# A change to a kernel

A Trainium2 kernel in Tile. Each change is traced through the code before it is run; then its result is given, and at the end why.

## The inputs

From the reference program:

~~~python
D_MODEL = 2048
BATCH = 1
SEQ = 512
DEPTH = 1
D_MIX = D_MODEL
D_FF = 4 * D_MODEL
CONV_W = 4
CHUNK = 64
EPS = 1e-6
ROPE_BASE = 10000.0
RWKV_LN_EPS = 64e-5
GDN_HEADS = 4
GDN_DK = D_MIX // 16
GDN_DV = D_MIX // 16
GDN_QK = GDN_HEADS * GDN_DK
GDN_V = GDN_HEADS * GDN_DV
GDN_PW = 2 * GDN_QK + 2 * GDN_V + 2 * GDN_HEADS
RET_HEADS = 4
RET_DV = D_MIX // 16
RET_DK = RET_DV // 2
RET_QK = RET_HEADS * RET_DK
RET_V = RET_HEADS * RET_DV
RET_PW = 2 * RET_QK + 2 * RET_V
M2_HEADS = 8
M2_HEADDIM = D_MIX // 32
M2_GROUPS = 2
M2_STATE = 128
M2_W = M2_HEADS * M2_HEADDIM
M2_BC = M2_GROUPS * M2_STATE
M2_PW = 2 * M2_W + 2 * M2_BC + M2_HEADS
RW_HEADS = 8
RW_N = D_MIX // 32
RW_W = RW_HEADS * RW_N
RW_W_LORA = 32
RW_A_LORA = 32
RW_G_LORA = 96
RW_PW = 3 * RW_W + RW_W_LORA + RW_A_LORA + RW_G_LORA
P_TOTAL = GDN_PW + RET_PW + M2_PW + RW_PW
kernel_name = 'hybrid_parallel_heads_block'
_first_inputs = setup_inputs
_narrow_inputs = setup_inputs
~~~

The reference program's inputs, by name, type and shape:

~~~text
x: float32 [1, 512, 2048]
norm1_w: float32 [1, 2048]
w_in: float32 [1, 2048, 6832]
gdn_conv_w: float32 [1, 4, 1536]
gdn_a_log: float32 [1, 4]
gdn_dt_bias: float32 [1, 4]
gdn_norm_w: float32 [1, 128]
ret_norm_w: float32 [1, 512]
m2_conv_w: float32 [1, 4, 1024]
m2_conv_b: float32 [1, 1024]
m2_a_log: float32 [1, 8]
m2_dt_bias: float32 [1, 8]
m2_d: float32 [1, 8]
m2_norm_w: float32 [1, 512]
rw_mu: float32 [1, 1696]
rw_w0: float32 [1, 512]
rw_w_up: float32 [1, 32, 512]
rw_a0: float32 [1, 512]
rw_a_up: float32 [1, 32, 512]
rw_g_up: float32 [1, 96, 512]
rw_k_k: float32 [1, 512]
rw_k_a: float32 [1, 512]
rw_r_k: float32 [1, 8, 64]
rw_ln_w: float32 [1, 512]
rw_ln_b: float32 [1, 512]
w_out: float32 [1, 2048, 2048]
norm2_w: float32 [1, 2048]
w_ffn_up: float32 [1, 2048, 8192]
w_ffn_down: float32 [1, 8192, 2048]
final_norm_w: float32 [2048]
~~~

## The kernel

This version passes the check below. Parts that the changes do not touch are left out, as marked.

~~~python
import math
from contextlib import ExitStack
import numpy as np
import concourse.bass as bass
import concourse.tile as tile
from concourse import mybir
from concourse._compat import with_exitstack
F32 = mybir.dt.float32
F32R = mybir.dt.float32r
AF = mybir.ActivationFunctionType
ALU = mybir.AluOpType
AX = mybir.AxisListType
PSUM = bass.MemoryType.PSUM
T = 512
D = 2048
DFF = 8192
EPS = 1e-6
RW_EPS = 64e-5
DECAY_C = 0.5 * math.exp(-0.5)
GDN0, RET0, M20, RW0 = 0, 2056, 3592, 5136
ORDER = [("D", 0), ("A", 0), ("D", 1), ("A", 1), ("D", 2), ("A", 2), ("D", 3), ("A", 3),
         ("C", 0), ("C", 1), ("B", 0), ("B", 1)]
QUANTUM = 4
# ... lines 24 to 40 left out
BLOCKS = _blocks()
PART = "--" + "".join(k * {"D": 3, "A": 4, "C": 6, "B": 6}[k] for k, _ in ORDER)
NBLK = len(BLOCKS)
_P = {}
_np = 0
for _n, _w in [("mu0", 1), ("mu1", 1), ("mu", 12), ("gconv", 48), ("mconv", 32), ("mconvb", 8),
               ("w0", 4), ("a0", 4), ("kk", 4), ("ka", 4), ("rk", 4), ("lnw", 4), ("lnb", 4),
               ("gnw", 1), ("rnw", 4), ("mnw", 4), ("alog", 12), ("dtb", 12), ("md", 8)]:
    _P[_n] = (_np, _w)
    _np += _w
NPAR = _np
_C = {}
# ... lines 53 to 59 left out
NCON = _nc
_L = ["reset", "dmask", "cos", "sin"]
# ... lines 62 to 64 left out
    def put(n, a):
        if n in _L:
            wide[_L.index(n)] = a
            return
        o, w = _C[n]
        c[:, o:o + w] = np.broadcast_to(a, (128, w)) if np.ndim(a) < 2 else a
# ... lines 71 to 84 left out
    def level(r, n, b):
        cc = np.arange(n)[None, :]
        return (r // (2 * b) == cc // (2 * b)) & (r % (2 * b) >= b) & (cc % (2 * b) < b)
# ... lines 88 to 107 left out
def _params(x):
    c = np.zeros((128, NPAR), np.float32)
    def put(n, a, k=0):
        o, _ = _P[n]
        a = np.asarray(a)
        if a.ndim == 1:
            a = a[:, None]
        c[:a.shape[0], o + k:o + k + a.shape[1]] = a
    mu = x["rw_mu"][0]
    put("mu0", np.concatenate([mu[1600:1696], mu[1568:1600]]))
    put("mu1", mu[1536:1568])
    put("mu", mu[:1536].reshape(12, 128).T)
    put("gconv", x["gdn_conv_w"][0].reshape(4, 12, 128).transpose(2, 1, 0).reshape(128, 48))
    put("mconv", x["m2_conv_w"][0].reshape(4, 8, 128).transpose(2, 1, 0).reshape(128, 32))
    put("mconvb", x["m2_conv_b"][0].reshape(8, 128).T)
    for n, k in [("w0", "rw_w0"), ("a0", "rw_a0"), ("kk", "rw_k_k"), ("ka", "rw_k_a"), ("rk", "rw_r_k"),
                 ("lnw", "rw_ln_w"), ("lnb", "rw_ln_b"), ("rnw", "ret_norm_w"), ("mnw", "m2_norm_w")]:
        put(n, x[k][0].reshape(4, 128).T)
    put("gnw", x["gdn_norm_w"][0])
    put("alog", np.broadcast_to(np.concatenate([x["gdn_a_log"][0], x["m2_a_log"][0]]), (128, 12)))
    put("dtb", np.broadcast_to(np.concatenate([x["gdn_dt_bias"][0], x["m2_dt_bias"][0]]), (128, 12)))
    put("md", np.broadcast_to(x["m2_d"][0], (128, 8)))
    return c
def _arrays(x):
# ... lines 132 to 148 left out
    return {
# ... lines 150 to 155 left out
        "lora": lora,
        "params": _params(x),
        "consts": _consts()[0],
        "wide": _consts()[1],
# ... lines 160 to 163 left out
def tile_trunk(ctx: ExitStack, tc: tile.TileContext, ins, out, dbg=None, parts="DACBOF"):
    nc = tc.nc
    V, A, PE, G = nc.vector, nc.scalar, nc.tensor, nc.gpsimd
    pool = lambda name, bufs, **kw: ctx.enter_context(tc.tile_pool(name=name, bufs=bufs, **kw))
    cp = pool("c", 1)
    pa = pool("a", 8)
    pw = pool("w", 3)
    pd = pool("d", 1, space=bass.MemoryType.DRAM)
    mix = ExitStack()
    ps = mix.enter_context(tc.tile_pool(name="s", bufs=1))
    pp = pool("pp", 2, space=PSUM)
    pm = pool("pm", 6, space=PSUM)
    NS, NM = 26, 6
    S = lambda n="s", dt=F32: ps.tile([128, 512], dt, tag="s", name=n, bufs=NS)
    M = lambda n="m": ps.tile([128, 1024], F32, tag="m", name=n, bufs=NM)
    BK = lambda n="bk": pm.tile([128, 512], F32, tag="bk", name=n)
    small = lambda n, w: ps.tile([128, w], F32, tag=f"q{w}", name=n, bufs=6)
    E128 = lambda n: ps.tile([128, 128], F32, tag="e", name=n, bufs=8)
    E8 = lambda n: E128(n).rearrange("p (c j) -> p c j", c=8)
    def keep_o(m, o):
        o_tiles[m] = pd.tile([128, 512], F32, tag=f"o{m}", name=f"o{m}")
        nc.sync.dma_start(o_tiles[m], o)
        debug(f"o{m}", o)
    con = cp.tile([128, NCON], F32, name="con")
    par = cp.tile([128, NPAR], F32, name="par")
    wide = {}
    def C(n, a=0, w=None):
        if n in _L:
            if n not in wide:
                wide[n] = S(n)
                nc.scalar.dma_start(wide[n], ins["wide"][_L.index(n)])
            return wide[n][:, a:a + (w or 512)]
        return con[:, _C[n][0] + a:_C[n][0] + a + (w or _C[n][1])]
    Pm = lambda n, a=0, w=1: par[:, _P[n][0] + a:_P[n][0] + a + w]
    ident = C("ident")
    def bc(ap, shape):
        return ap.broadcast_to(shape)
    def debug(name, ap):
        if dbg is not None and name in dbg:
            nc.sync.dma_start(dbg[name], ap)
    seq = []
    use = [b for b in range(NBLK) if b < 2 or PART[b] in parts]
    seq += [(ins["win"][b, q], 8 * len(BLOCKS[b])) for b in use for q in range(2)]
    if "O" in parts:
        seq += [(ins["wout"][n, q], 1024) for n in range(4) for q in (6, 7, 0, 1)]
        seq += 2 * [(ins["wout"][n, q], 1024) for n in range(4) for q in (4, 5, 2, 3)]
    if "F" in parts:
        def up(g, fs=range(4)):
            return [(ins["wup"][4 * g + f, q], 1024) for f in fs for q in range(2)]
        def down(g):
            return [(ins["wdn"][2 * g + q, n], 1024) for n in range(4) for q in range(2)]
        seq += up(0, (0, 1)) + up(0)
        for g in range(16):
            if g < 15:
                seq += up(g + 1)
            seq += down(g)
    raws, halves = {}, {}
    st = {"l": 0, "s": 0, "n": 0}
    def halves_of(i, w):
        if 2 <= i < 4:
            return S("wh", F32R), S("wl", F32R)
        if i >= len(seq) - 8 and "F" in parts:
            both = AT("wd").rearrange("p a t -> p (a t)")
            return both[:, :1024], both[:, 1024:]
        return [pw.tile([128, 1024], F32R, tag=t, name=t, bufs=3) for t in ("hi", "lo")]
    def ahead(more=0, by=V):
        while True:
            if st["s"] < min(st["l"], st["n"] + 2 + more):
                r, w = raws.pop(st["s"])
                h, l = halves_of(st["s"], w)
                A.copy(h[:, :w], r[:, :w])
                by.tensor_tensor(l[:, :w], r[:, :w], h[:, :w].bitcast(F32), op=ALU.subtract)
                halves[st["s"]] = (h, l)
                st["s"] += 1
            elif st["l"] < min(len(seq), st["n"] + 3 + more):
                ap, w = seq[st["l"]]
                r = pw.tile([128, 1024], F32, tag="raw", name="raw", bufs=2)
                nc.sync.dma_start(r[:, :w], ap[:, :w])
                raws[st["l"]] = (r, w)
                st["l"] += 1
            else:
                return
    def weights(more=0):
        ahead(more)
        w = halves.pop(st["n"])
        st["n"] += 1
        return w
    def split(dst_h, dst_l, src):
        A.copy(dst_h, src)
        V.tensor_tensor(dst_l, src, dst_h.bitcast(F32), op=ALU.subtract)
    mhalf = cp.tile([128, 16], F32, name="mhalf")
    phalf = cp.tile([128, 16], F32, name="phalf")
    G.memset(mhalf, -0.5)
    G.memset(phalf, 0.5)
    warm = small("warm", 2)
    A.activation(warm, mhalf[:, 0:2], AF.Tanh)
    EN = mybir.EngineType
    order = tc.manual_schedule(engines={EN.PE, EN.SP})
    order.__enter__()
    xt = {}
    def load_x(t):
        xt[t] = [S(f"x{t}_{i}") for i in range(4)]
        for i in range(4):
            nc.sync.dma_start(xt[t][i], ins["x"][128 * t:128 * t + 128, 512 * i:512 * i + 512])
    rows = [S(f"row{i}")[0:1] for i in range(4)]
    for i in range(4):
        nc.scalar.dma_start(rows[i], ins["norms"][0:1, 512 * i:512 * i + 512])
    load_x(0)
    nc.scalar.dma_start(con[:, 0:128], ins["consts"][:, 0:128])
    one = cp.tile([1, 128], F32, name="one")
    G.memset(one, 1.0)
    load_x(1)
    def row_bc(i):
        bk = BK()
        PE.matmul(bk, one, rows[i], start=True, stop=True)
        r = S(f"nw{i}")
        V.tensor_copy(r, bk)
        return r
    def rsqrt(dst, src, n):
        G.tensor_tensor(dst, src, mhalf[:, :n], op=ALU.pow)
    def squares(ss, src, i):
        A.activation(S("junk"), src, AF.Square, accum_out=ss[:, i:i + 1])
    def mean_rsqrt(src, ss=None):
        s1 = small("s1", 2)
        if ss is None:
            ss = small("ss", 4)
            for i in range(4):
                squares(ss, src[i], i)
        V.tensor_reduce(s1[:, 0:1], ss, axis=AX.X, op=ALU.add)
        V.tensor_scalar(s1[:, 0:1], s1[:, 0:1], 1.0 / D, EPS, op0=ALU.mult, op1=ALU.add)
        rsqrt(s1[:, 1:2], s1[:, 0:1], 1)
        return s1[:, 1:2]
    def norm_i(src, rs, row, dst, i):
        V.scalar_tensor_tensor(dst[i], src[i], rs, row[i], op0=ALU.mult, op1=ALU.mult)
    def norm(src, rs, row, dst):
        for i in range(4):
            norm_i(src, rs, row, dst, i)
    def norm_T(xn, ah, al, t, parts=range(4)):
        for i in parts:
            bk = BK()
            for k in range(4):
                PE.transpose(bk[:, 128 * k:128 * k + 128], xn[i][:, 128 * k:128 * k + 128], ident)
            c = slice(128 * t, 128 * t + 128)
            split(ah[i][:, :, c], al[i][:, :, c], bk.rearrange("p (k t) -> p k t", k=4))
    AT = lambda n: pa.tile([128, 4, 512], F32R, tag="a", name=n)
    ahi = [AT(f"ah{i}") for i in range(4)]
    alo = [AT(f"al{i}") for i in range(4)]
    nrow = [row_bc(i) for i in range(4)]
    rs0 = mean_rsqrt(xt[0])
    ahead(by=G)
    load_x(2)
    rs1 = mean_rsqrt(xt[1])
    norm(xt[0], rs0, nrow, xt[0])
    norm_T(xt[0], ahi, alo, 0)
    norm(xt[1], rs1, nrow, xt[1])
    load_x(3)
    ahead(2)
    nc.sync.dma_start(par, ins["params"])
    nc.sync.dma_start(con[:, 128:], ins["consts"][:, 128:])
    lora = M("lora")
    nc.sync.dma_start(lora, ins["lora"])
    norm_T(xt[1], ahi, alo, 1)
    norm(xt[2], mean_rsqrt(xt[2]), nrow, xt[2])
    hb = cp.tile([128, 8], F32, name="hb")
    A.mul(hb[:, 0:4], Pm("w0", 0, 4), 0.5)
    A.mul(hb[:, 4:8], Pm("a0", 0, 4), 0.5)
    omu = cp.tile([128, 14], F32, name="omu")
    V.tensor_scalar(omu, Pm("mu0", 0, 14), -1.0, 1.0, op0=ALU.mult, op1=ALU.add)
    oka = cp.tile([128, 4], F32, name="oka")
    V.tensor_scalar(oka, Pm("ka", 0, 4), -1.0, 1.0, op0=ALU.mult, op1=ALU.add)
    hn = cp.tile([128, 9], F32, name="hn")
    A.mul(hn[:, 0:5], Pm("gnw", 0, 5), 0.5)
    hmd = cp.tile([128, 8], F32, name="hmd")
    A.mul(hmd, Pm("md", 0, 8), 0.5)
    blk = [0]
    def proj():
        w = len(BLOCKS[use[blk[0]]])
        blk[0] += 1
        acc = pp.tile([128, 512], F32, tag="pp", name="acc")
        n = 0
        for q in range(2):
            h, l = weights()
            for k in range(8):
                kk = 8 * q + k
                wh, wl = h[:, w * k:w * k + w], l[:, w * k:w * k + w]
                rh, rl = ahi[kk // 4][:, kk % 4], alo[kk // 4][:, kk % 4]
                for a, b in ((wh, rh), (wh, rl), (wl, rh)):
                    PE.matmul(acc[:w], a, b, start=n == 0, stop=n == 47)
                    n += 1
                    if n % QUANTUM == 0 and n < 48:
                        yield "Q"
        ahead()
        yield "Q"
        return acc
    def lora_proj():
        wts = [weights(more=2) for _ in range(4)]
        accs = [pp.tile([128, 512], F32, tag="pp", name="acc") for _ in range(2)]
        for th in range(2):
            ts = slice(256 * th, 256 * th + 256)
            for b in range(2):
                w, n = len(BLOCKS[b]), 0
                for kk in range(16):
                    h, l = wts[2 * b + kk // 8]
                    k = kk % 8
                    wh, wl = h[:, w * k:w * k + w], l[:, w * k:w * k + w]
                    rh, rl = ahi[kk // 4][:, kk % 4, ts], alo[kk // 4][:, kk % 4, ts]
                    for x, y in ((wh, rh), (wh, rl), (wl, rh)):
                        PE.matmul(accs[b][:w, ts], x, y, start=n == 0, stop=n == 47)
                        n += 1
                if th == 0:
                    if b == 0:
                        norm(xt[3], mean_rsqrt(xt[3]), nrow, xt[3])
                    norm_T(xt[2 + b], ahi, alo, 2 + b)
                yield "Q"
        ahead()
        blk[0] += 2
        return accs
    o_tiles = {}
    def shift(acc, mu, om, rows=slice(0, 128), dst=None):
        m = dst if dst is not None else S("mix")
        A.activation(m[rows], acc[rows], AF.Copy, scale=om[rows])
        V.scalar_tensor_tensor(m[rows, 1:512], acc[rows, 0:511], mu[rows], m[rows, 1:512], op0=ALU.mult, op1=ALU.add)
        return m
    keep = cp.tile([128, 4, 60], F32, name="keep")
    lx = {}
    def lora_blocks():
        b0, b1 = yield from lora_proj()
        m0 = S("m0")
        shift(b0, Pm("mu0"), omu[:, 0:1], dst=m0)
        A.activation(m0[:96], m0[:96], AF.Tanh, scale=0.5)
        V.tensor_scalar(m0[:96], m0[:96], 0.5, 0.5, op0=ALU.mult, op1=ALU.add)
        lx["m0"] = m0
        m1 = S("m1")
        shift(b1, Pm("mu1"), omu[:, 1:2], rows=slice(0, 32), dst=m1)
        A.activation(m1[:32], m1[:32], AF.Tanh)
        A.copy(m1[32:48], b1[32:48])
        lx["m1"] = m1
        yield "P"
        yield 6
        bk = BK()
        for c in range(4):
            PE.transpose(bk[:, 16 * c:16 * c + 16], m1[32:48, 128 * c:128 * c + 128], ident[32:48, 32:48])
        b3 = bk[:, 0:64].rearrange("p (c k) -> p c k", c=4)
        beta, dt, la = keep[:, :, 0:4], keep[:, :, 4:16], keep[:, :, 16:28]
        A.activation(beta, b3[:, :, 0:4], AF.Tanh, scale=0.5)
        V.tensor_scalar(beta, beta, 0.5, 0.5, op0=ALU.mult, op1=ALU.add)
        u = ps.tile([128, 6, 48], F32, tag="u6", name="u", bufs=1)
        v = lambda i: u[:, i].rearrange("p (c k) -> p c k", c=4)
        V.tensor_tensor(v(0), b3[:, :, 4:16], bc(Pm("dtb", 0, 12).unsqueeze(1), (128, 4, 12)), op=ALU.add)
        A.activation(u[:, 1], u[:, 0], AF.Abs)
        A.activation(u[:, 1], u[:, 1], AF.Exp, scale=-1.0)
        V.tensor_scalar(u[:, 2], u[:, 1], 2.0, None, op0=ALU.add)
        V.reciprocal(u[:, 2], u[:, 2])
        V.tensor_tensor(u[:, 2], u[:, 2], u[:, 1], op=ALU.mult)
        V.tensor_tensor(u[:, 3], u[:, 2], u[:, 2], op=ALU.mult)
        V.tensor_scalar(u[:, 4], u[:, 3], 2.0 / 19, None, op0=ALU.mult)
        for k in range(8, 0, -1):
            V.scalar_tensor_tensor(u[:, 4], u[:, 4], 2.0 / (2 * k + 1), u[:, 3], op0=ALU.add, op1=ALU.mult)
        V.scalar_tensor_tensor(u[:, 4], u[:, 4], 2.0, u[:, 2], op0=ALU.add, op1=ALU.mult)
        V.tensor_scalar(u[:, 5], u[:, 0], 0.0, None, op0=ALU.max)
        V.tensor_tensor(dt, v(4), v(5), op=ALU.add)
        ea = small("ea", 12)
        A.activation(ea, Pm("alog", 0, 12), AF.Exp)
        V.scalar_tensor_tensor(la, dt, -1.0, bc(ea.unsqueeze(1), (128, 4, 12)), op0=ALU.mult, op1=ALU.mult)
        lx["beta"], lx["dt"], lx["la"] = beta, dt, la
        yield 12
        lc = small("lc", 48)
        V.tensor_copy(lc.rearrange("p (c k) -> p c k", c=4), la)
        bk = BK()
        for i, m in enumerate(("uincl", "mgt", "ones")):
            PE.matmul(bk[:, 48 * i:48 * i + 48], C(m), lc, start=True, stop=True)
        ex = cp.tile([128, 3, 4, 12], F32, name="ex")
        A.activation(ex.rearrange("p a c k -> p (a c k)"), bk[:, 0:144], AF.Exp)
        lx["eg"], lx["etail"], lx["etot"] = ex[:, 0], ex[:, 1], ex[:, 2]
    def inverse_base(LT16, cnt):
        XT16 = E8("XT16")[:, :cnt]
        V.tensor_copy(XT16, bc(C("i16").unsqueeze(1), (128, cnt, 16)))
        for i in range(15, 0, -1):
            xi, tm = E8("xi")[:, :cnt], E8("xm")[:, :cnt]
            w = slice(i, 16)
            V.stream_shuffle(xi[:, :, w], XT16[:, :, w], [(p // 16) * 16 + i for p in range(32)])
            V.tensor_tensor(tm[:, :, w], xi[:, :, w], bc(LT16[:, :, i:i + 1], (128, cnt, 16 - i)), op=ALU.mult)
            V.tensor_tensor(XT16[:, :, w], XT16[:, :, w], tm[:, :, w], op=ALU.subtract)
            yield 1
        return XT16
    def rwkv(j):
        v3 = lambda q: q.rearrange("p (c t) -> p c t", c=8)
        half = (slice(0, 64), slice(64, 128))
        cols = slice(128 * j, 128 * j + 128)
        m0, m1 = lx["m0"], lx["m1"]
        r = shift((yield from proj()), Pm("mu", j), omu[:, 2 + j:3 + j])
        bk = BK()
        PE.matmul(bk, lora[0:32, 512 + 128 * j:640 + 128 * j], m1[0:32], start=True, stop=True)
        sw = S("sw")
        A.activation(sw, bk, AF.Tanh, scale=0.5, bias=hb[:, j:j + 1])
        V.tensor_scalar(sw, sw, 1.0, None, op0=ALU.add)
        cs = S("cs")
        V.tensor_tensor_scan(cs, C("reset"), sw, 0.0, ALU.mult, ALU.add)
        gn = v3(S("gn"))
        A.activation(gn, v3(cs), AF.Exp, scale=-DECAY_C)
        gi = S("gi")
        A.activation(gi, cs, AF.Exp, scale=DECAY_C)
        gc = small("gc", 8)
        V.tensor_copy(gc, gn[:, :, 63])
        k = shift((yield from proj()), Pm("mu", 4 + j), omu[:, 6 + j:7 + j])
        bk = BK()
        PE.matmul(bk, lora[96:128, cols], m0[96:128], start=True, stop=True)
        a = S("a")
        A.activation(a, bk, AF.Tanh, scale=0.5, bias=hb[:, 4 + j:5 + j])
        V.tensor_scalar(a, a, 0.5, 0.5, op0=ALU.mult, op1=ALU.add)
        kr = S("kr")
        V.tensor_scalar(kr, k, Pm("kk", j), None, op0=ALU.mult)
        sq = S("sq")
        A.activation(sq, kr, AF.Square)
        kp = S("kp")
        V.tensor_scalar(kp, a, Pm("ka", j), oka[:, j:j + 1], op0=ALU.mult, op1=ALU.add)
        V.tensor_tensor(kp, kp, k, op=ALU.mult)
        v = shift((yield from proj()), Pm("mu", 8 + j), omu[:, 10 + j:11 + j])
        yield "P"
        bk = BK()
# ... lines 484 to 488 left out
        V.tensor_reduce(n2, v3(nd), axis=AX.X, op=ALU.add)
        V.tensor_scalar(n2, n2, EPS, None, op0=ALU.add)
        V.reciprocal(n2, n2)
        V.tensor_scalar(nn2, n2, -1.0, None, op0=ALU.mult)
        rk = S("rk")
        V.scalar_tensor_tensor(rk, r, Pm("rk", j), kp, op0=ALU.mult, op1=ALU.mult)
        AR = M("AR").rearrange("p (c x t) -> p c x t", c=8, x=2)
        KB = M("KB").rearrange("p (c x t) -> p c x t", c=8, x=2)
# ... lines 497 to 499 left out
        V.tensor_tensor(kr, kr, a, op=ALU.mult)
# ... lines 501 to 505 left out
        VX = [v3(S("VX0")), v3(S("VX1"))]
# ... lines 507 to 517 left out
        V.tensor_tensor(bv, bk, v, op=ALU.mult)
        yield 4
        KT = []
        for h in range(2):
# ... lines 522 to 525 left out
            A.copy(kt, v3(bk))
            KT.append(kt)
            yield 1
        Ph = []
        for h in range(2):
            p = M("Ph").rearrange("p (c x t) -> p c x t", c=8, x=2)
            for q in range(2):
# ... lines 533 to 539 left out
                yield 1
            Ph.append(p)
        rb = (half[1], half[0])
        cm = S("cm")
# ... lines 544 to 552 left out
        XT = v3(S("XT"))
# ... lines 554 to 556 left out
        def quad(fn_l, fn_r):
            bk = v3(BK())
            for c in range(8):
                for h in range(2):
                    PE.matmul(bk[rb[h], c], fn_l(h, c), fn_r(h, c), start=True, stop=True)
            return bk
        X = v3(S("X"))
        A.copy(X, quad(lambda h, c: XT[rb[h], c], lambda h, c: C("i2")[rb[h]]))
        yield 2
        for lv in range(2):
            bk = quad(lambda h, c: Ph[h][rb[h], c, 0], lambda h, c: X[rb[h], c])
            U = v3(S("U"))
# ... lines 569 to 577 left out
        Y = v3(S("Y"))
        Sx = None
        for c in range(8):
            Z = E128("Z")[:, 0:64]
# ... lines 582 to 616 left out
        V.tensor_reduce(mu8, Y, axis=AX.X, op=ALU.add)
        V.tensor_scalar(mu8, mu8, 1.0 / 64, None, op0=ALU.mult)
        V.tensor_tensor(Y, Y, bc(mu8.unsqueeze(2), (128, 8, 64)), op=ALU.subtract)
# ... lines 620 to 622 left out
        V.tensor_reduce(va, sq, axis=AX.X, op=ALU.add)
        V.tensor_scalar(va, va, 1.0 / 64, RW_EPS, op0=ALU.mult, op1=ALU.add)
        rs = small("rs", 8)
        rsqrt(rs, va, 8)
        V.tensor_tensor(Y, Y, bc(rs.unsqueeze(2), (128, 8, 64)), op=ALU.mult)
        bg = BK()
        PE.matmul(bg, lora[0:96, cols], m0[0:96], start=True, stop=True)
# ... lines 630 to 637 left out
        o = S("oD")
        V.scalar_tensor_tensor(o, bk, Pm("lnw", j), bv, op0=ALU.mult, op1=ALU.add)
        V.scalar_tensor_tensor(o, o, Pm("lnb", j), g, op0=ALU.add, op1=ALU.mult)
        keep_o(12 + j, o)
    def conv(acc, wname, blkno, bias=None):
        o = S("cv")
        w = lambda i: Pm(wname, 4 * blkno + i)
        if bias is None:
            A.activation(o, acc, AF.Copy, scale=w(3))
        else:
            A.activation(o, acc, AF.Identity, scale=w(3), bias=bias)
        for s in (1, 2, 3):
            V.scalar_tensor_tensor(o[:, s:512], acc[:, 0:512 - s], w(3 - s), o[:, s:512], op0=ALU.mult, op1=ALU.add)
        return o
    def silu2(dst, x):
        th = S("th")
        A.activation(th, x, AF.Tanh, scale=0.5)
        V.scalar_tensor_tensor(dst, th.rearrange("p (c t) -> p c t", c=4), 1.0, x.rearrange("p (c t) -> p c t", c=4),
                               op0=ALU.add, op1=ALU.mult)
    def q4(ap):
        return ap.rearrange("p (c t) -> p c t", c=4)
    def decays(k):
        lam = q4(S("lam"))
        V.tensor_tensor(lam, bc(C("mgt").unsqueeze(1), (128, 4, 128)), bc(lx["la"][:, :, k:k + 1], (128, 4, 128)), op=ALU.mult)
        return lam
    def decayT(lam):
        bk = BK()
        for c in range(4):
            PE.matmul(bk[:, 128 * c:128 * c + 128], lam[:, c], C("uincl"), start=True, stop=True)
        e = S("e")
        A.activation(e, bk, AF.Exp)
        return q4(e)
    def gdn(h):
        KQ = M("KQ").rearrange("p (c x t) -> p c x t", c=4, x=2)
# ... lines 672 to 684 left out
        def four_T(src):
            bk = q4(BK())
            for c in range(4):
                PE.transpose(bk[:, c], src(c), ident)
            return bk
        def sums(bk, ss):
            jk = q4(S("jk"))
            A.activation(jk, bk, AF.Square)
            V.tensor_reduce(ss, jk, axis=AX.X, op=ALU.add)
# ... lines 694 to 701 left out
        V.tensor_scalar(rk, rk, 0.5, None, op0=ALU.mult)
        V.tensor_tensor(gs, gs, bc(E.unsqueeze(2), (128, 4, 128)), op=ALU.mult)
# ... lines 704 to 708 left out
        LT, QT = q4(S("LT")), q4(S("QT"))
# ... lines 710 to 727 left out
        XT = q4(S("XT"))
# ... lines 729 to 731 left out
        def four(fn_l, fn_r):
            bk = q4(BK())
            for c in range(4):
                PE.matmul(bk[:, c], fn_l(c), fn_r(c), start=True, stop=True)
            return bk
        X = q4(S("X"))
        A.copy(X, four_T(lambda c: XT[:, c]))
        yield 2
        for lv in range(3):
            bk = four(lambda c: LT[:, c], lambda c: X[:, c])
            U = q4(S("U"))
# ... lines 743 to 751 left out
        O = q4(S("O"))
        Sx = None
        for c in range(4):
            if Sx is None:
                R = vs[:, c]
            else:
                zb = BK("zb")
                PE.matmul(zb[:, :128], KQ[:, c, 0], Sx, start=True, stop=True)
                R = E128("R")
# ... lines 761 to 789 left out
        A.activation(sq, O, AF.Square)
        va, rs = small("va", 4), small("rs", 4)
        V.tensor_reduce(va, sq, axis=AX.X, op=ALU.add)
        V.scalar_tensor_tensor(va, va, 1.0 / 128, eq, op0=ALU.mult, op1=ALU.add)
        rsqrt(rs, va, 4)
        V.tensor_tensor(O, O, bc(rs.unsqueeze(2), (128, 4, 128)), op=ALU.mult)
        yield 6
        bk = four_T(lambda c: O[:, c])
        o = S("oA")
        V.scalar_tensor_tensor(q4(o), bk, hn[:, 0:1], q4(zg), op0=ALU.mult, op1=ALU.mult)
        keep_o(h, o)
    def tposes(dst, src, engine=None):
        bk = q4(BK())
        for c in range(4):
            PE.transpose(bk[:, c], src[:, 128 * c:128 * c + 128], ident)
        if dst is not None:
            A.copy(dst, bk)
        return bk
    def ssd(g):
        h4 = lambda ap: ap.rearrange("p c (h v) -> p c h v", h=4)
        B2, C2 = S("B2"), S("C2")
        lam = decays(4 + 4 * g)
        silu2(q4(B2), conv((yield from proj()), "mconv", 4 + g, Pm("mconvb", 4 + g)))
        Mh = [decayT(lam)]
        lam = decays(5 + 4 * g)
        silu2(q4(C2), conv((yield from proj()), "mconv", 6 + g, Pm("mconvb", 6 + g)))
        Bt = q4(S("Bt"))
        tposes(Bt, B2)
        Mh.append(decayT(lam))
        lam = decays(6 + 4 * g)
        x2 = M("x2").rearrange("p (c y) -> p c y", c=4)
        xc = S("xc")
        silu2(q4(xc), conv((yield from proj()), "mconv", 2 * g, Pm("mconvb", 2 * g)))
        bk = q4(BK())
        for c in range(4):
# ... lines 825 to 827 left out
        V.tensor_tensor(cb, bk, bc(C("uincl").unsqueeze(1), (128, 4, 128)), op=ALU.mult)
        Mh.append(decayT(lam))
        lam = decays(7 + 4 * g)
        xc1 = S("xc1")
        silu2(q4(xc1), conv((yield from proj()), "mconv", 2 * g + 1, Pm("mconvb", 2 * g + 1)))
        tposes(x2[:, :, 0:128], xc)
        Mh.append(decayT(lam))
        for hh in range(4):
            V.tensor_tensor(Mh[hh], Mh[hh], cb, op=ALU.mult)
# ... lines 837 to 840 left out
        dt8 = ps.tile([128, 4, 4], F32, tag="dt8", name="dt8", bufs=2)
        V.tensor_scalar(dt8, lx["dt"][:, :, 4 + 4 * g:8 + 4 * g], 0.125, None, op0=ALU.mult)
        xd = M("xd").rearrange("p (c y) -> p c y", c=4)
        V.tensor_tensor(h4(xd), h4(x2), bc(dt8.unsqueeze(3), (128, 4, 4, 64)), op=ALU.mult)
# ... lines 845 to 858 left out
        V.tensor_tensor(h4(xd), h4(xd), bc(lx["etail"][:, :, 4 + 4 * g:8 + 4 * g].unsqueeze(3), (128, 4, 4, 64)), op=ALU.mult)
        V.tensor_tensor(h4(x2), h4(x2), bc(hmd[:, 4 * g:4 * g + 4].unsqueeze(1).unsqueeze(3), (128, 4, 4, 64)), op=ALU.mult)
        V.tensor_tensor(y, y, x2, op=ALU.add)
        yield 3
        H = None
        for c in range(4):
            if H is not None:
                qb = BK("qb")
                PE.matmul(qb[:, 0:256], C2[:, 128 * c:128 * c + 128], H, start=True, stop=True)
                oi = ps.tile([128, 256], F32, tag="oi2", name="oi2", bufs=2)
# ... lines 869 to 871 left out
            if c < 3:
                sb = BK("sb")
                PE.matmul(sb[:, 0:256], Bt[:, c], xd[:, c], start=True, stop=True)
                Hn = ps.tile([128, 256], F32, tag="H", name="H", bufs=2)
# ... lines 876 to 881 left out
                H = Hn
                yield 2
        V.tensor_tensor(y, y, zs, op=ALU.mult)
        va, rs = small("va", 4), small("rs", 4)
        for c in range(4):
            sq = S("sq")
            A.activation(sq[:, 0:256], y[:, c], AF.Square, accum_out=va[:, c:c + 1])
        V.tensor_scalar(va, va, 1.0 / 256, 4 * EPS, op0=ALU.mult, op1=ALU.add)
        rsqrt(rs, va, 4)
        V.tensor_tensor(y, y, bc(rs.unsqueeze(2), (128, 4, 256)), op=ALU.mult)
        yield 7
        for b in range(2):
# ... lines 894 to 896 left out
            o = S("oC")
            A.activation(q4(o), bk, AF.Copy, scale=Pm("mnw", 2 * g + b))
            keep_o(8 + 2 * g + b, o)
            yield 1
    def ret(j):
        swap = [i ^ 1 for i in range(32)]
        def rot(acc):
            q = S("rq")
            A.copy(q, acc)
            r = S("rr")
            V.tensor_tensor(r, q, C("cos"), op=ALU.mult)
            V.stream_shuffle(q, q, swap)
            V.tensor_tensor(q, q, C("sin"), op=ALU.mult)
            V.tensor_tensor(r, r, q, op=ALU.add)
            return r
# ... lines 912 to 914 left out
        V.tensor_tensor(qd, qr, bc(C("qdec", 128 * j, 128).unsqueeze(1), (128, 4, 128)), op=ALU.mult)
        kf = rot((yield from proj()))
        kr = q4(kf)
        v0, v1 = S("rv0"), S("rv1")
        A.copy(v0, (yield from proj()))
        kd = S("kd").rearrange("p (c h d) -> p c h d", c=4, h=2)
        bk = tposes(None, kf)
        V.tensor_tensor(kd, bk.rearrange("p c (h d) -> p c h d", h=2),
                        bc(C("kdec", 2 * j, 2).unsqueeze(1).unsqueeze(3), (128, 4, 2, 64)), op=ALU.mult)
        vt = [q4(S("vt0")), q4(S("vt1"))]
        PT = [q4(S("PT0")), q4(S("PT1"))]
        def scores(hh):
            bk = q4(BK())
            for c in range(4):
                PE.matmul(bk[:, c], kr[half[hh], c], qr[half[hh], c], start=True, stop=True)
            V.tensor_tensor(PT[hh], bk, bc(C("dmask", 128 * (2 * j + hh), 128).unsqueeze(1), (128, 4, 128)), op=ALU.mult)
        A.copy(v1, (yield from proj()))
        tposes(vt[0], v0)
        scores(0)
        zg = [S("zg0"), S("zg1")]
        silu2(q4(zg[0]), (yield from proj()))
        tposes(vt[1], v1)
        scores(1)
        sb = q4(BK("sb"))
        R = q4(S("R"))
        for hh in range(2):
            for c in range(3):
                PE.matmul(sb[half[hh], c], kd[:, c, hh], vt[hh][:, c], start=True, stop=True)
        V.tensor_copy(R[:, 0], sb[:, 0])
        for c in (1, 2):
            V.scalar_tensor_tensor(R[:, c], R[:, c - 1], C("rdec", j, 1), sb[:, c], op0=ALU.mult, op1=ALU.add)
        silu2(q4(zg[1]), (yield from proj()))
        yield "P"
        ocs = []
        for hh in range(2):
            ob = q4(BK("ob"))
            for c in range(4):
                PE.matmul(ob[:, c], PT[hh][:, c], vt[hh][:, c], start=True, stop=c == 0)
                if c > 0:
                    PE.matmul(ob[:, c], qd[half[hh], c], R[half[hh], c - 1], start=False, stop=True)
            mu4, va, rs = small("mu4", 4), small("va", 4), small("rs", 4)
            V.tensor_reduce(mu4, ob, axis=AX.X, op=ALU.add)
            V.tensor_scalar(mu4, mu4, 1.0 / 128, None, op0=ALU.mult)
            oc = q4(S("oc"))
            V.tensor_tensor(oc, ob, bc(mu4.unsqueeze(2), (128, 4, 128)), op=ALU.subtract)
            sq = q4(S("sq"))
            A.activation(sq, oc, AF.Square)
            V.tensor_reduce(va, sq, axis=AX.X, op=ALU.add)
            V.tensor_scalar(va, va, 1.0 / 128, EPS, op0=ALU.mult, op1=ALU.add)
            rsqrt(rs, va, 4)
            V.tensor_tensor(oc, oc, bc(rs.unsqueeze(2), (128, 4, 128)), op=ALU.mult)
            ocs.append(oc)
            yield 3
        yield 6
        for hh in range(2):
            bk = q4(BK())
            for c in range(4):
                PE.transpose(bk[:, c], ocs[hh][:, c], ident)
            o = S("oB")
            V.scalar_tensor_tensor(q4(o), bk, hn[:, 1 + 2 * j + hh:2 + 2 * j + hh], q4(zg[hh]), op0=ALU.mult, op1=ALU.mult)
            keep_o(4 + 2 * j + hh, o)
    units = {"D": rwkv, "A": gdn, "C": ssd, "B": ret}
    active = []
    def tick():
        for a in list(active):
            a[1] -= 1
            while a[1] <= 0:
                w = next(a[0], None)
                if w is None:
                    active.remove(a)
                    break
                a[1] = w
    def run(gen):
        for v in gen:
            if v == "P":
                active.append([gen, 1])
                return
            tick()
    def og_load(g):
        ol = []
        for i in range(4):
            ol.append(S("ol"))
            nc.scalar.dma_start(ol[i], o_tiles[4 * g + i])
        return ol
    run(lora_blocks())
    order.__exit__(None, None, None)
    order = tc.manual_schedule(engines={EN.PE})
    order.__enter__()
    ols = {}
    for kind, j in ORDER:
        if (kind, j) == ORDER[-1] and "O" in parts:
            ols = {g: og_load(g) for g in (3, 0)}
        if kind in parts:
            run(units[kind](j))
    if "O" not in parts:
        while active:
            tick()
        order.__exit__(None, None, None)
        mix.close()
        return
    groups = {}
    def og(g, ol):
        hi, lo = AT(f"oh{g}"), AT(f"ol{g}")
        groups[g] = [(hi[:, i], lo[:, i]) for i in range(4)]
        for i in range(4):
            split(*groups[g][i], ol[i])
    def wout(accs, order, ts=range(4)):
        last = len(order) * 2 - 1
        for qi in range(len(order) * 2):
            h, l = weights()
            grp = groups[order[qi // 2]]
            for acc, t in zip(accs, ts):
                tt = slice(128 * t, 128 * t + 128)
                for k in range(2):
                    gh, gl = grp[2 * (qi % 2) + k]
                    ws = slice(512 * k, 512 * k + 512)
                    PE.matmul(acc, gh[:, tt], h[:, ws], start=qi == 0 and k == 0, stop=False)
                    PE.matmul(acc, gh[:, tt], l[:, ws], start=False, stop=False)
                    PE.matmul(acc, gl[:, tt], h[:, ws], start=False, stop=qi == last and k == 1)
                yield "Q"
    def wout_add(accs, n, ts=range(4)):
        for acc, t in zip(accs, ts):
            V.tensor_tensor(ht[t][n], ht[t][n], acc, op=ALU.add)
    for g in (3, 0):
        og(g, ols[g])
    accs = [BK("wo") for _ in range(4)]
    for _ in wout(accs, (3, 0)):
        tick()
    while active:
        tick()
    order.__exit__(None, None, None)
    mix.close()
    pf = ctx.enter_context(tc.tile_pool(name="f", bufs=1, reuse_waits="tile"))
    S = lambda n="s", dt=F32: pf.tile([128, 512], dt, tag="s", name=n, bufs=32)
    small = lambda n, w: pf.tile([128, w], F32, tag=f"q{w}", name=n, bufs=6)
    ht = [[S(f"h{t}_{n}") for n in range(4)] for t in range(4)]
    HT = lambda n: pf.tile([128, 512], F32R, tag="h1", name=n, bufs=16)
    def load_h(n, t):
        nc.sync.dma_start(ht[t][n], ins["x"][128 * t:128 * t + 128, 512 * n:512 * n + 512])
    nrow2 = [S(f"n2w{i}") for i in range(4)]
    todo = []
    def step():
        if todo:
            next(todo[0], None) is None and todo.pop(0)
    def bring():
        for t in range(4):
            load_h(1, t)
            yield 1
        for g in (2, 1):
            groups[g] = [(HT("obh"), HT("obl")) for _ in range(4)]
            ol = []
            for i in range(4):
                ol.append(S("ol"))
                nc.sync.dma_start(ol[i], o_tiles[4 * g + i])
                if i:
                    split(*groups[g][i - 1], ol[i - 1])
                yield 1
            split(*groups[g][3], ol[3])
        for n in (2, 3):
            for t in range(4):
                load_h(n, t)
                yield 1
        for i in range(4):
            nc.sync.dma_start(nrow2[i], ins["norms"][1:2, 512 * i:512 * i + 512].broadcast_to([128, 512]))
            yield 1
    for t in range(4):
        load_h(0, t)
    wout_add(accs, 0)
    todo.append(bring())
    for n in range(1, 4):
        accs = [pp.tile([128, 512], F32, tag="pp", name="acc") if n == 1 and t < 2 else BK("wo") for t in range(4)]
        for _ in wout(accs, (3, 0)):
            step()
        wout_add(accs, n)
    def norm2(t, ss):
        rs = mean_rsqrt(None, ss)
        xn = [S("xn") for _ in range(4)]
        yield 1
        for i in range(4):
            norm_i(ht[t], rs, nrow2, xn, i)
            yield 1
        for i in range(4):
            norm_T(xn, mhi, mlo, t, (i,))
            yield 1
    def pass2(th):
        ts = (2 * th, 2 * th + 1)
        ss = [small("ss", 4) for _ in ts]
        for n in range(4):
            accs = [BK("wo") for _ in ts]
            for _ in wout(accs, (2, 1), ts):
                step()
            wout_add(accs, n, ts)
            for t in ts:
                squares(ss[t % 2], ht[t][n], n)
        for t in ts:
            todo.append(norm2(t, ss[t % 2]))
    def up_half(th):
        ts = slice(256 * th, 256 * th + 256)
        for f in range(2):
            n = 0
            for q in range(2):
                h, l = weights()
                for k in range(8):
                    kk = 8 * q + k
                    wh, wl = h[:, 128 * k:128 * k + 128], l[:, 128 * k:128 * k + 128]
                    rh, rl = mhi[kk // 4][:, kk % 4, ts], mlo[kk // 4][:, kk % 4, ts]
                    for a, b in ((wh, rh), (wh, rl), (wl, rh)):
                        PE.matmul(accs[f][:, ts], a, b, start=n == 0, stop=n == 47)
                        n += 1
                    if k % 3 == 0:
                        step()
    def relu2(acc):
        r, s = S("r"), S("r2")
        A.activation(r, acc, AF.Relu)
        V.tensor_tensor(s, r, r, op=ALU.mult)
        hi, lo = HT("h1h"), HT("h1l")
        split(hi, lo, s)
        return hi, lo
    def mlp_up(fs=range(4)):
        res = []
        for f in fs:
            acc = pp.tile([128, 512], F32, tag="pp", name="acc")
            n = 0
            for q in range(2):
                h, l = weights()
                for k in range(8):
                    kk = 8 * q + k
                    wh, wl = h[:, 128 * k:128 * k + 128], l[:, 128 * k:128 * k + 128]
                    rh, rl = mhi[kk // 4][:, kk % 4], mlo[kk // 4][:, kk % 4]
                    for a, b in ((wh, rh), (wh, rl), (wl, rh)):
                        PE.matmul(acc, a, b, start=n == 0, stop=n == 47)
                        n += 1
            res.append(relu2(acc))
        return res
    def down_tile(hs, w, t, n):
        ts = slice(128 * t, 128 * t + 128)
        acc = BK("dn")
        for k in range(4):
            h, l = w[k // 2]
            ws = slice(512 * (k % 2), 512 * (k % 2) + 512)
            hh, hl = hs[k]
            PE.matmul(acc, hh[:, ts], h[:, ws], start=k == 0, stop=False)
            PE.matmul(acc, hh[:, ts], l[:, ws], start=False, stop=False)
            PE.matmul(acc, hl[:, ts], h[:, ws], start=False, stop=k == 3)
        V.tensor_tensor(ht[t][n], ht[t][n], acc, op=ALU.add)
    def mlp_down(hs, last=False):
        for n in range(4):
            w = [weights(2 * n if last else 0), weights(2 * n if last else 0)]
            for t in range(4):
                down_tile(hs, w, t, n)
    order = tc.manual_schedule(engines={mybir.EngineType.PE})
    order.__enter__()
    pass2(0)
    mhi = [AT(f"mh{i}") for i in range(4)]
    mlo = [AT(f"ml{i}") for i in range(4)]
    pass2(1)
    for t in range(4):
        for n in range(4):
            debug(f"h{t}_{n}", ht[t][n])
    if "F" not in parts:
        order.__exit__(None, None, None)
        return
    accs = [pp.tile([128, 512], F32, tag="pp", name="acc") for _ in range(2)]
    up_half(0)
    while todo:
        step()
    up_half(1)
    order.__exit__(None, None, None)
    cur = [relu2(acc) for acc in accs] + mlp_up((2, 3))
    for g in range(15):
        nxt = mlp_up()
        mlp_down(cur, last=g == 14)
        cur = nxt
    frow = [S(f"fw{i}") for i in range(4)]
    for i in range(4):
        nc.scalar.dma_start(frow[i], ins["norms"][2:3, 512 * i:512 * i + 512].broadcast_to([128, 512]))
    wl = [weights() for _ in range(8)]
    for t in range(4):
        ss, s1 = small("ss", 4), small("s1", 2)
        for n in range(4):
            down_tile(cur, wl[2 * n:2 * n + 2], t, n)
            A.activation(S("junk"), ht[t][n], AF.Square, accum_out=ss[:, n:n + 1])
        V.tensor_reduce(s1[:, 0:1], ss, axis=AX.X, op=ALU.add)
        V.tensor_scalar(s1[:, 0:1], s1[:, 0:1], 1.0 / D, EPS, op0=ALU.mult, op1=ALU.add)
        rsqrt(s1[:, 1:2], s1[:, 0:1], 1)
        for i in range(4):
            V.scalar_tensor_tensor(ht[t][i], ht[t][i], s1[:, 1:2], frow[i], op0=ALU.mult, op1=ALU.mult)
            (nc.sync, nc.scalar)[i % 2].dma_start(out[0, 128 * t:128 * t + 128, 512 * i:512 * i + 512], ht[t][i])
def kernel(**inputs):
    import concourse.bacc as _bacc
    from concourse.bass_utils import run_bass_kernel_spmd as _run
    nc = _bacc.Bacc("TRN2", target_bir_lowering=False, num_devices=1)
    arrays, ins = {}, {}
    for name, a in _arrays(inputs).items():
        arrays[f"in_{name}_dram"] = a
        ins[name] = nc.dram_tensor(f"in_{name}_dram", a.shape, mybir.dt.from_np(a.dtype), kind="ExternalInput").ap()
    out = nc.dram_tensor("out_0_dram", (1, T, D), F32, kind="ExternalOutput").ap()
    with tile.TileContext(nc) as tc:
        tile_trunk(tc, ins, out)
    r = _run(nc, [arrays], core_ids=[0])
    return r.results[0]["out_0_dram"]
~~~

## The check

Each version is built for the chip and then run in the instruction-level simulator with its race detector on. The run must end, and the outputs must be finite and agree with the reference within bounds. A version can fail by a data race, a semaphore race, a deadlock, NaN or inf, wrong values, a read of memory that it has not written, or a refusal by the build. The simulator fills memory that was never written with NaN and refuses most reads of bytes that still belong to an earlier tile. Tile gives a tile its slot at its first write; tiles of one tag take their slots in the order in which the code first writes them, while other ready work may be reordered; a deadlock over slots is found when the kernel is built.

## Change 1, to the kernel above

~~~diff
--- before.py
+++ after.py
@@ -258,8 +258,14 @@
     warm = small("warm", 2)
     A.activation(warm, mhalf[:, 0:2], AF.Tanh)
     EN = mybir.EngineType
-    order = tc.manual_schedule(engines={EN.PE, EN.SP})
-    order.__enter__()
+    order = []
+    def in_order(*engines):
+        if order:
+            order.pop().__exit__(None, None, None)
+        if engines:
+            order.append(tc.manual_schedule(engines=set(engines)))
+            order[0].__enter__()
+    in_order(EN.PE, EN.SP, EN.Activation, EN.DVE)
     xt = {}
     def load_x(t):
         xt[t] = [S(f"x{t}_{i}") for i in range(4)]
@@ -309,32 +315,31 @@
     ahi = [AT(f"ah{i}") for i in range(4)]
     alo = [AT(f"al{i}") for i in range(4)]
     nrow = [row_bc(i) for i in range(4)]
-    rs0 = mean_rsqrt(xt[0])
+    rs = [mean_rsqrt(xt[0]), mean_rsqrt(xt[1])]
+    norm(xt[0], rs[0], nrow, xt[0])
+    load_x(2)
+    load_x(3)
+    for i in range(4):
+        norm_T(xt[0], ahi, alo, 0, (i,))
+        norm_i(xt[1], rs[1], nrow, xt[1], i)
     ahead(by=G)
-    load_x(2)
-    rs1 = mean_rsqrt(xt[1])
-    norm(xt[0], rs0, nrow, xt[0])
-    norm_T(xt[0], ahi, alo, 0)
-    norm(xt[1], rs1, nrow, xt[1])
-    load_x(3)
+    for i in range(4):
+        norm_T(xt[1], ahi, alo, 1, (i,))
+    nc.sync.dma_start(par, ins["params"])
     ahead(2)
-    nc.sync.dma_start(par, ins["params"])
     nc.sync.dma_start(con[:, 128:], ins["consts"][:, 128:])
     lora = M("lora")
     nc.sync.dma_start(lora, ins["lora"])
-    norm_T(xt[1], ahi, alo, 1)
     norm(xt[2], mean_rsqrt(xt[2]), nrow, xt[2])
-    hb = cp.tile([128, 8], F32, name="hb")
-    A.mul(hb[:, 0:4], Pm("w0", 0, 4), 0.5)
-    A.mul(hb[:, 4:8], Pm("a0", 0, 4), 0.5)
-    omu = cp.tile([128, 14], F32, name="omu")
-    V.tensor_scalar(omu, Pm("mu0", 0, 14), -1.0, 1.0, op0=ALU.mult, op1=ALU.add)
-    oka = cp.tile([128, 4], F32, name="oka")
-    V.tensor_scalar(oka, Pm("ka", 0, 4), -1.0, 1.0, op0=ALU.mult, op1=ALU.add)
-    hn = cp.tile([128, 9], F32, name="hn")
-    A.mul(hn[:, 0:5], Pm("gnw", 0, 5), 0.5)
-    hmd = cp.tile([128, 8], F32, name="hmd")
-    A.mul(hmd, Pm("md", 0, 8), 0.5)
+    hb, omu, oka, hn, hmd = (cp.tile([128, w], F32, name=n) for n, w in
+                             (("hb", 8), ("omu", 14), ("oka", 4), ("hn", 9), ("hmd", 8)))
+    def derived():
+        A.mul(hb[:, 0:4], Pm("w0", 0, 4), 0.5)
+        A.mul(hb[:, 4:8], Pm("a0", 0, 4), 0.5)
+        V.tensor_scalar(omu, Pm("mu0", 0, 14), -1.0, 1.0, op0=ALU.mult, op1=ALU.add)
+        V.tensor_scalar(oka, Pm("ka", 0, 4), -1.0, 1.0, op0=ALU.mult, op1=ALU.add)
+        A.mul(hn[:, 0:5], Pm("gnw", 0, 5), 0.5)
+        A.mul(hmd, Pm("md", 0, 8), 0.5)
     blk = [0]
     def proj():
         w = len(BLOCKS[use[blk[0]]])
@@ -356,7 +361,8 @@
         yield "Q"
         return acc
     def lora_proj():
-        wts = [weights(more=2) for _ in range(4)]
+        wts = [halves.pop(i) for i in range(4)]
+        st["n"] = 4
         accs = [pp.tile([128, 512], F32, tag="pp", name="acc") for _ in range(2)]
         for th in range(2):
             ts = slice(256 * th, 256 * th + 256)
@@ -375,6 +381,8 @@
                         norm(xt[3], mean_rsqrt(xt[3]), nrow, xt[3])
                     norm_T(xt[2 + b], ahi, alo, 2 + b)
                 yield "Q"
+        in_order(EN.PE)
+        derived()
         ahead()
         blk[0] += 2
         return accs
@@ -997,9 +1005,6 @@
             nc.scalar.dma_start(ol[i], o_tiles[4 * g + i])
         return ol
     run(lora_blocks())
-    order.__exit__(None, None, None)
-    order = tc.manual_schedule(engines={EN.PE})
-    order.__enter__()
     ols = {}
     for kind, j in ORDER:
         if (kind, j) == ORDER[-1] and "O" in parts:
@@ -1009,7 +1014,7 @@
     if "O" not in parts:
         while active:
             tick()
-        order.__exit__(None, None, None)
+        in_order()
         mix.close()
         return
     groups = {}
@@ -1042,7 +1047,7 @@
         tick()
     while active:
         tick()
-    order.__exit__(None, None, None)
+    in_order()
     mix.close()
     pf = ctx.enter_context(tc.tile_pool(name="f", bufs=1, reuse_waits="tile"))
     S = lambda n="s", dt=F32: pf.tile([128, 512], dt, tag="s", name=n, bufs=32)
@@ -1162,8 +1167,7 @@
             w = [weights(2 * n if last else 0), weights(2 * n if last else 0)]
             for t in range(4):
                 down_tile(hs, w, t, n)
-    order = tc.manual_schedule(engines={mybir.EngineType.PE})
-    order.__enter__()
+    in_order(EN.PE)
     pass2(0)
     mhi = [AT(f"mh{i}") for i in range(4)]
     mlo = [AT(f"ml{i}") for i in range(4)]
@@ -1172,14 +1176,14 @@
         for n in range(4):
             debug(f"h{t}_{n}", ht[t][n])
     if "F" not in parts:
-        order.__exit__(None, None, None)
+        in_order()
         return
     accs = [pp.tile([128, 512], F32, tag="pp", name="acc") for _ in range(2)]
     up_half(0)
     while todo:
         step()
     up_half(1)
-    order.__exit__(None, None, None)
+    in_order()
     cur = [relu2(acc) for acc in accs] + mlp_up((2, 3))
     for g in range(15):
         nxt = mlp_up()
~~~

### Trace

1. Hunks, in order.
- `in_order` replaces `order`; the prologue now fixes the order of PE, SP, Activation and DVE instead of PE and SP.
- Prologue: both `mean_rsqrt` come first; `load_x(2)` and `load_x(3)` move ahead of `norm_T(xt[0])`; `ahead(by=G)` moves behind it; `norm_T(xt[1])` moves ahead of `ahead(2)`; `hb, omu, oka, hn, hmd` are written in `derived()`. Tags touched: "s" (26 slots), "raw" (2), "hi"/"lo" (3), "bk" (6), "q2"/"q4" (6), "a" (8).
- `lora_proj` pops `halves` 0..3 directly and sets `st["n"] = 4`.
- The end of `lora_proj` calls `in_order(EN.PE)`, `derived()`, `ahead()`.
- The remaining hunks replace enter/exit pairs by `in_order` calls.

2. Scope pairing. `in_order(EN.PE)` in `lora_proj` pops the four-engine scope and pushes a PE scope; `order[0]` is the new entry because the list was emptied. `in_order()` before `mix.close()` pops it, `in_order(EN.PE)` before `pass2(0)` pushes, `in_order()` after `up_half(1)` pops. `wout(accs, order, ...)` has its own parameter `order`, which does not reach the list. `EN.Activation` and `EN.DVE` are new names; no finding rests on them.

3. Do `halves` 0..3 exist at the pop? `ahead(by=G)` with n=0: loads run while l<3, splits while s<min(l,2). Sequence: load 0, split 0, load 1, split 1, load 2; l=3, s=2. `ahead(2)`: limits 5 and 4. Split 2, load 3, split 3, load 4; l=5, s=4. All four keys exist. Entries 2 and 3 take `S("wh")`, `S("wl")`, four "s" tiles. The closing `ahead()` with n=4 splits 4 and 5 and loads 5 and 6; then `proj` pops 4.

4. Tags "raw", "hi", "lo". Raw 2 needs raw 0 released by `A.copy` and the Pool subtract, both written before it. Raw 4 needs raw 2, released by split 2, written earlier. Raw 4 is held until the closing `ahead()`; raw 5 takes the slot of raw 3. "hi"/"lo" hold entries 0 and 1 until the last `b == 0` matmul, and splits 4 and 5 now come after all lora matmuls in program order. The Pool subtract touches SBUF only.

5. Reads of the derived tiles. The first read of `omu` is `shift(b0, Pm("mu0"), omu[:, 0:1], dst=m0)`, after `yield from lora_proj()` returns and so after `derived()`. `hb`, `oka`, `hn`, `hmd` are read in the units, later still. `derived()` reads `par`, written by `nc.sync.dma_start(par, ins["params"])` earlier. `ident` is read from `con`, whose first part is loaded before `norm_T`; the offsets in `_C` are left out.

6. Tag "s" in write order, 26 slots, up to the x loads. Rows: 4. `load_x(0)`: 8. `load_x(1)`: 12. `nrow`: 4 more written, each `rows[i]` released after its `PE.matmul(bk, one, rows[i], ...)`. Held: x0, x1, nw = 12. Eight `junk` tiles are written by ACT and have no reader, so each releases after its own write. `load_x(2)` and `load_x(3)` bring the held count to 20, with 6 free. Tiles of one tag take their slots in the order in which the code first writes them, so x2 waits behind the junk writes on ACT, which read only x0 and x1, issued earlier on SP. No cycle here.

7. After the loads. `norm_T(xt[0], ..., (i,))` releases x0_i after four transposes: held 16. `norm_T(xt[1])` releases x1: held 12. `ahead(2)` adds wh, wl twice: 16. `mean_rsqrt(xt[2])` adds four short-lived junk tiles. In `lora_proj`, junk for xt[3], then `norm_T(xt[2])` and `norm_T(xt[3])` release eight more. Under a free pool the peak is 20 plus junk in flight.

8. Would a round-robin assignment of slots give a cycle? Number the writes: rows 0-3, x0 4-7, x1 8-11, nw 12-15, junk 16-23, x2 24-27, x3 28-31, wh/wl 32-35, junk 36-39. x2_2 and x2_3 (26, 27) follow rows 0 and 1, and x3_0, x3_1 follow rows 2, 3, all released. x3_2 and x3_3 (30, 31) follow x0_0 and x0_1, released by the transposes in `norm_T(xt[0])`. These come later in code but run on PE and need `norm(xt[0])`, `ident` and a bank, nothing behind the x3 loads on SP. wh/wl follow x0_2..x1_1, released earlier in code. Junk 38 and 39 would follow nw0 and nw1, still read by `norm(xt[2])` and `norm(xt[3])`. That case also arises in the passing order, where 36 writes precede them in some permutation: rows, x0, x1, nw, 8 junk, 8 x, 4 wh/wl are the same 36, so junk 38 falls on nw0 there too, and `norm(xt[2], mean_rsqrt(xt[2]), ...)` would wait on itself. The passing result rules that assignment out; slots come from the free pool, and step 7 stands.

9. Fixed order on four engines. Every fixed queue follows code order, every data dependency points backward in code, and every slot needed at a first write is released by instructions written before it (steps 4, 7). Check the interleaved loop. Trip i=0: PE transposes xt[0][0] into a bank, ACT copies to `ahi[0][:, :, 0:128]`, DVE subtracts into `alo[0]`, then DVE `norm_i` on xt[1][0] using `rs[1]`. Trips 1 to 3 repeat with i. `rs[1]` comes from the Pool `rsqrt`, whose input is written by DVE before `norm(xt[0])`. The Pool is unordered and its two subtracts depend on ACT copies that wait for raw DMAs on SP, behind x3 loads that have free slots.

10. Small tags and banks. "q2": warm, two `s1` live together, then one each for xt[2] and xt[3]: five of six. "q4": four `ss`. "bk": four for `row_bc`, each released by its copy, then one per `norm_T` part, released by its split. The Trainium skill, PSUM — Partial Sum Buffer, warns that an ACT read and a DVE read of one bank at once collide. In `split` the DVE reads `dst_h.bitcast(F32)`, which the ACT copy writes, so the two reads of `bk` are ordered.

11. Data seen by the lora matmuls. `th == 0` reads columns 0:256 of `ahi`/`alo`, written by `norm_T` for t=0 and t=1, both before `lora_proj`. In the new loop `norm_i(xt[1], ..., i)` covers i=0..3 once each, before `norm_T(xt[1], ..., (i,))`. `norm(xt[2])` precedes `norm_T(xt[2])`; xt[3] is normed at b=0 and transposed at b=1; `th == 1` follows. `wts[2 * b + kk // 8]` indexes the same four entries in the same order. `_arrays`, `_blocks` and `_consts` are partly left out; the widths are unchanged by the diff.

12. After the early switch to PE-only order, SP is free for the rest of `lora_blocks`; its raw loads follow tag order and their slots are released by splits. Tile still draws every wait, and no explicit wait was removed.

13. Weighing. No certain fault was found. The riskiest new access is the pop of `halves` 0..3 together with the early x2/x3 loads under four fixed queues; `ahead(2)` closes the first with s=4, and 20 held tiles against `NS = 26` close the second. The remaining possibility is a slot deadlock found at build. The forecast is a pass.

Verdict before the run: it passes the check (chance of passing: 77 in 100).

### Result

The version passed the check.

## Why change 1 passed

A near version deadlocked:

~~~text
DeadlockException: Deadlock detected!
Tile raw_311 (needed by I-312, InstDMACopy from kernel.py::241) is waiting for a slot of tag 'raw' (without tag= or offset=, a tile's tag is its name) of pool 'w' (bufs=2); all of that tag's slots are held by raw_299, raw_305.
Tile hi_301 (needed by I-303, InstTensorCopy from kernel.py::234) is waiting for a slot of tag 'hi' (without tag= or offset=, a tile's tag is its name) of pool 'w' (bufs=3); all of that tag's slots are held by hi_216, hi_222, hi_295.
If the tiles on a line above must be live at the same time, raise bufs= for their tag or give some of them another tag.
  line 1215, in kernel: with tile.TileContext(nc) as tc:
~~~

From that version to this one:

~~~diff
--- before.py
+++ after.py
@@ -362,5 +362,6 @@
         return acc
     def lora_proj():
-        wts = [weights(more=2) for _ in range(4)]
+        wts = [halves.pop(i) for i in range(4)]
+        st["n"] = 4
         accs = [pp.tile([128, 512], F32, tag="pp", name="acc") for _ in range(2)]
         for th in range(2):
~~~

The weak place is tag "hi" (`bufs=3`), now that ACT and DVE follow code order. The deciding rule comes from the code and the message: on a fixed queue, a first write must not wait for a slot that only later work on that queue frees.

After `ahead(2)`, l=5, s=4, n=0. Entries 0 and 1 hold two "hi" slots until the `th == 1`, `b == 0` matmuls, which need the `split` calls of `norm_T(xt[2 + b], ...)` on ACT and DVE.

In the near version, `weights(more=2)` raises `st["n"]` on each call, so calls 2 to 4 write splits 4, 5, 6 and loads 5, 6, 7 before those matmuls. Split 4 takes the third slot. The `A.copy` of split 5 has none and blocks ACT ahead of the splits that would free one. Likely hi_216, hi_222 and hi_295 are entries 0, 1 and 4, and hi_301 is entry 5. Likely raw_299 and raw_305 are 5 and 6, so raw_311 (7) waits as a consequence. That deadlock gave no program.

The original kernel had the same line, but fixed only PE and SP, so ACT and DVE could run other ready work. `wts = [halves.pop(i) for i in range(4)]` with `st["n"] = 4` defers splits 4 and 5 to the closing `ahead()`. On the chip: not run.

The trace in hindsight. Step 4 decided it: "splits 4 and 5 now come after all lora matmuls", with the counts of step 3, which hold. Step 13 ranked the keys of `halves` and tag "s" as riskiest; the near run shows tag "hi" under the fixed ACT order was the weak place.

Step 1 is false in "`load_x(2)` and `load_x(3)` move ahead of `norm_T(xt[0])`": `load_x(2)` already preceded it, and only `load_x(3)` crossed. Its last line is also inexact: the hunk after `run(lora_blocks())` deletes the scope switch and puts no `in_order` call there, because that switch moved into `lora_proj`.

Step 5 rested on left-out `_C` offsets for `ident`; step 6 guessed when unread `junk` tiles release; step 8 inferred slot assignment from the passing kernel. The result settles that `EN.Activation` and `EN.DVE` build and that no slot deadlock arises.

To carry over. When a change fixes the order of more engines, count for each prefetch the live tiles of its tag at the first write against `bufs`, and check that the work freeing a slot is not written later on a fixed queue.
